# A change to a kernel

A Trainium2 kernel in raw Bass. Each change is traced through the code before it is run; then its result is given, and at the end why.

## The inputs

From the reference program:

~~~python
D_MODEL = 1024
BATCH = 1
SEQ = 512
DEPTH = 2
CHUNK = 64
EPS = 1e-6
NEG_INF = -1e30
ATTN_HEADS = 8
ATTN_KV_HEADS = 2
ATTN_GROUP = ATTN_HEADS // ATTN_KV_HEADS
ATTN_HEAD_DIM = 64
ATTN_WIDTH = ATTN_HEADS * ATTN_HEAD_DIM
ATTN_KV_WIDTH = ATTN_KV_HEADS * ATTN_HEAD_DIM
WINDOW = 128
WINDOW_CHUNKS = WINDOW // CHUNK
BAND = WINDOW_CHUNKS * CHUNK
NUM_BUCKETS = 32
MAX_DISTANCE = 128
POOL_WIDTH = D_MODEL // 2
POOL_WINDOWS = (2, 4, 8, 16)
POOL_GROUPS = len(POOL_WINDOWS)
POOL_GROUP_DIM = POOL_WIDTH // POOL_GROUPS
SSM_WIDTH = D_MODEL
SSM_HEAD_DIM = 64
SSM_HEADS = SSM_WIDTH // SSM_HEAD_DIM
SSM_GROUPS = 4
SSM_HEADS_PER_GROUP = SSM_HEADS // SSM_GROUPS
SSM_STATE = 128
SSM_CONV = 4
SSM_CHUNK = CHUNK
SSM_CONV_DIM = SSM_WIDTH + 2 * SSM_GROUPS * SSM_STATE
N_BRANCHES = 3
IN_WIDTH = sum(IN_SPLITS)
kernel_name = "hybrid_gated_streaming_block"
_drawn_inputs = setup_inputs
def setup_inputs(seed: int = 0) -> dict:
    key = jax.random.key(seed)
    ks = jax.random.split(key, 24)
    f32 = jnp.float32
    def nrm(k, shape, sc):
        return jax.random.normal(k, shape, f32) * sc
    dt0 = jnp.exp(jax.random.uniform(ks[12], (DEPTH, SSM_HEADS), f32, float(np.log(1e-3)), float(np.log(1e-1))))
    return {
        'x': nrm(ks[0], (BATCH, SEQ, D_MODEL), 1.0),
        'c': nrm(ks[1], (BATCH, D_MODEL), 1.0),
        'w_ada': nrm(ks[2], (DEPTH, D_MODEL, 3 * D_MODEL), 0.5 * D_MODEL ** -0.5),
        'b_ada': nrm(ks[3], (DEPTH, 3 * D_MODEL), 0.02),
        'norm_w': 1.0 + nrm(ks[4], (DEPTH, D_MODEL), 0.02),
        'w_in': nrm(ks[5], (DEPTH, D_MODEL, IN_WIDTH), D_MODEL ** -0.5),
        'rel_bias': nrm(ks[6], (NUM_BUCKETS, ATTN_HEADS), 0.5),
        'attn_sinks': nrm(ks[7], (DEPTH, ATTN_HEADS), 1.0),
        'pool_w': nrm(ks[8], (DEPTH, POOL_GROUPS, POOL_GROUP_DIM, POOL_GROUP_DIM), POOL_GROUP_DIM ** -0.5),
        'pool_scale': 1.0 + nrm(ks[9], (DEPTH, POOL_WIDTH), 0.1),
        'conv_w': nrm(ks[10], (DEPTH, SSM_CONV, SSM_CONV_DIM), SSM_CONV ** -0.5),
        'conv_b': nrm(ks[11], (DEPTH, SSM_CONV_DIM), 0.02),
        'dt_bias': dt0 + jnp.log(-jnp.expm1(-dt0)),
        'a_log': jnp.log(jax.random.uniform(ks[13], (DEPTH, SSM_HEADS), f32, 1.0, 16.0)),
        'd_skip': 1.0 + nrm(ks[14], (DEPTH, SSM_HEADS), 0.1),
        'ssm_norm_w': 1.0 + nrm(ks[15], (DEPTH, SSM_WIDTH), 0.02),
        'w_pa': nrm(ks[16], (DEPTH, ATTN_WIDTH, D_MODEL), ATTN_WIDTH ** -0.5),
        'w_pb': nrm(ks[17], (DEPTH, POOL_WIDTH, D_MODEL), POOL_WIDTH ** -0.5),
        'w_pc': nrm(ks[18], (DEPTH, SSM_WIDTH, D_MODEL), SSM_WIDTH ** -0.5),
        'w_out': nrm(ks[19], (DEPTH, D_MODEL, D_MODEL), D_MODEL ** -0.5),
        'final_norm_w': 1.0 + nrm(ks[20], (D_MODEL,), 0.02),
    }
def setup_inputs(seed=0):
    import zlib
    import numpy as np
    out = dict(_drawn_inputs(seed))
    spreads = {}
    factors = {'norm_w': 6.944,
     'rel_bias': 4.758,
     'attn_sinks': 8.0,
     'pool_scale': 4.02,
     'conv_b': 64.0,
     'd_skip': 200.0,
     'ssm_norm_w': 192.149,
     'final_norm_w': 27.304,
     'a_log': 2.864}
    for name, (base, spread) in spreads.items():
        noise = np.random.default_rng([zlib.crc32(name.encode()), seed]).standard_normal(out[name].shape)
        drawn = base * np.exp(spread * noise) if base else spread * noise
        out[name] = __import__('jax').numpy.asarray(drawn.astype(out[name].dtype))
    for name, factor in factors.items():
        out[name] = (out[name] * factor).astype(out[name].dtype)
    return out
~~~

## The kernel

This version passes the check below. Parts that the changes do not touch are left out, as marked.

~~~python
from contextlib import ExitStack
import numpy as np
import concourse.bass as bass
from concourse import mybir
F32 = mybir.dt.float32
F32R = mybir.dt.float32r
ALU = mybir.AluOpType
ACT = mybir.ActivationFunctionType
AX_X = mybir.AxisListType.X
ds = bass.ds
P = 128
SEQ, D, DEPTH = 512, 1024, 2
CHUNK = 64
PAIR = 2 * CHUNK
PAIRS = SEQ // PAIR
KT = D // P
# ... lines 17 to 23 left out
BT_ = PW // P
# ... lines 25 to 33 left out
U_QKV, U_GA, U_Z, U_XBC, U_MIX, U_B, U_C, U_OUT, COUPLES = 0, 3, 5, 9, 17, 29, 37, 45, 49
# ... lines 35 to 37 left out
WIDE = [(0, 0), (0, 1), (1, 0), (1, 1), (2, 0), (2, 1)]
QUARTERS = 4
HALF = SEQ // 2
FOLD = D // 32
OWN = (0, 3, 4, 3)
# ... lines 43 to 52 left out
    half = BUCKETS // 2
# ... lines 54 to 69 left out
def build(nc, x, c, w_ada, b_ada, norm_w, w_in, rel_bias, attn_sinks, pool_w, pool_scale, conv_w, conv_b, dt_bias,
# ... lines 71 to 80 left out
    with ExitStack() as ctx:
        def sb(name, shape, dt=F32):
            return ctx.enter_context(nc.sbuf_tensor(name, shape, dt))
        def sem(name):
            return ctx.enter_context(nc.semaphore(name))
        def sem2(name):
            return [sem(f"{name}{b}") for b in range(2)]
        x_tok = sb("x_tok", [P, PAIRS, D])
        h_hi = sb("h_hi", [P, KT, SEQ], F32R)
# ... lines 90 to 101 left out
        ident = sb("ident", [P, P])
# ... lines 103 to 105 left out
        gmul = sb("gmul", [P, KT])
# ... lines 107 to 120 left out
        buf_b = tmp[:, 5120:5632]
# ... lines 122 to 130 left out
        gate_row = nc.dram_tensor("gate_row", [D], F32).ap()
# ... lines 132 to 143 left out
        out_norm = zs[:, 0:2, :].rearrange("p a b -> p (a b)")
        g_log, g_inv, g_tmp = buf_r[:, 0:512], buf_x[:, 0:512], buf_x[:, 512:1024]
        main = [ctx.enter_context(nc.psum_tensor(f"main{b}", [P, SEQ], F32)) for b in range(2)]
        psA = ctx.enter_context(nc.psum_tensor("psA", [P, 1024], F32))
        psB = ctx.enter_context(nc.psum_tensor("psB", [P, 1024], F32))
        psC = ctx.enter_context(nc.psum_tensor("psC", [P, 1024], F32))
        psA_halves = psA[:, 0:512], psA[:, 512:1024]
        psC0, psC1 = psC[:, 0:512], psC[:, 512:1024]
        s_raw, s_split = sem2("raw_loaded"), sem2("w_split")
        s_rawx = [[sem(f"raw_wide_loaded{u}{half}") for half in range(2)] for u in range(3)]
        s_hi = sem2("w_hi_done")
        s_tile, s_evac = sem2("tile_product"), sem2("tile_evacuated")
        s_first, s_outp = sem("first_columns_of_out_rows"), sem2("out_product")
        s_gm, s_grw, s_gr, s_gw = sem("gate_columns"), sem("gate_row_written"), sem("gate_row_loaded"), sem2("w_gated")
        s_unf, s_xn, s_xnd, s_xnT = (sem("ada_unfolded"), sem("x_rows_scaled_by_act"), sem("x_rows_scaled_by_dve"),
# ... lines 159 to 175 left out
        s_gsl, s_gsu, s_gsm = sem2("gate_slab_loaded"), sem2("gate_slab_used"), sem("gate_summed")
# ... lines 177 to 180 left out
        rms = tuple(sem(f"rms_{n}") for n in ("mean", "root", "done", "spread"))
# ... lines 182 to 204 left out
        s_fw, s_u, s_out = sem("final_norm_row_loaded"), sem("final_weighted"), sem("out_written")
        s_fc = [sem(f"final_scaled{t}") for t in range(PAIRS)]
        s_dve, s_act = sem("dve_chain"), sem("act_chain")
# ... lines 208 to 216 left out
        q_mean, q_root, q_inv, q_tmp = sm[:, 2, 0:4], sm[:, 2, 4:8], sm[:, 3, 0:4], sm[:, 3, 4:8]
        def heads_of(buf, h, n):
            return buf.rearrange("p (h n) -> p h n", h=h, n=n)
        stage_x = xbc[:, 0:8, :].rearrange("p a b -> p (a b)").rearrange("p (t n) -> p t n", n=D)
# ... lines 221 to 237 left out
        wide_ps = [main[0][:, :], main[1][:, :], psA[:, 0:512], psA[:, 512:1024], psB[:, 0:512], psB[:, 512:1024]]
# ... lines 239 to 242 left out
        def cols_of(half):
            return slice(half * SEQ, (half + 1) * SEQ)
        def turned(k):
            return (psA, psC)[k // BT_][:, k % BT_ * HALF:(k % BT_ + 1) * HALF]
        def evac_count(l, t):
            return l * COUPLES + U_OUT + t + 1
        def norm_of(l, t):
            return (2, 3, 4, 4)[t] if l == 0 else (5, 5, 6, 7)[t]
        def h_count(l, k, half=0):
# ... lines 252 to 258 left out
        def w_bufs(l, u, b):
            if is_pre(l, u):
                i = 2 * u + b
                return couple_raw[u + 1][:, :, b * P:(b + 1) * P], wide_hi[i], wide_lo[i]
            if is_wide(l, u):
                i = 2 * u + b - 2
                return couple_raw[u][:, :, b * P:(b + 1) * P], wide_hi[i], wide_lo[i]
            if (l, u) == (0, 0):
                return couple_raw[0][:, :, b * P:(b + 1) * P], w_hi[:, b], w_lo[:, b]
            return raw[:, b], w_hi[:, b], w_lo[:, b]
        def part_count(l, u, half, b):
            if l == 0 and u < U_GA:
                return u + 1 + U_GA * half
            return halves_before(l, u) + half + 1
# ... lines 273 to 281 left out
        def _(sp):
            sp.dma_start(stage_e[0:KT, :], c.rearrange("b (a p) -> (b a) p", p=P)).then_inc(s_crow, 16)
            def quarter(q):
                n = D // QUARTERS
                for g in range(KT // 2):
# ... lines 287 to 290 left out
                    if q == 3:
                        for k in (2 * g, 2 * g + 1):
                            if k < OWN[1]:
                                sp.wait_ge(s_prod, PROD0[1] + k + 1)
                            else:
                                sp.wait_ge(s_adau, ADAQ0[1] + k - OWN[1] + (2 if k == KT - 1 else 1))
# ... lines 297 to 304 left out
            def load(l, u, b, w, col, kt=KT):
                if (l, u) == (0, U_GA):
                    for e in range(2):
                        sp.wait_ge(s_split[e], part_count(0, 0, 1, e))
                else:
                    sp.wait_ge(s_split[b], halves_before(l, u))
                sp.dma_start(raw[:, b, 0:kt, :], w[l, :, 0:kt, col:col + P]).then_inc(s_raw[b], 16)
            def load_out(l, k):
                u, b = U_OUT + k // 2, k % 2
                sp.wait_ge(s_split[b], halves_before(l, u))
# ... lines 315 to 321 left out
            for t in range(PAIRS):
                sp.dma_start(x_tok[:, t, :], x_t[:, t, :]).then_inc(s_xrow[t], 16)
# ... lines 324 to 347 left out
            for l in range(DEPTH):
# ... lines 349 to 387 left out
                for p in range(0, PAIRS):
                    u = p * MIX + U_MIX
                    if p == 0:
                        load(l, u, 0, w_in_t, p * P + COL_U)
                        load(l, u, 1, w_in_t, p * P + COL_GP)
                        load(l, u + 1, 0, w_in_t, COL_GL)
# ... lines 394 to 402 stand in the diff
                        load(l, u + 1 + m, 1, w_pa_t, (p * 2 + m) * P, BT_)
                    if p < PAIRS - 1:
                        load(l, u + MIX, 0, w_in_t, (p + 1) * P + COL_U)
# ... lines 406 to 414 left out
                def next_slab(l, half, k):
                    n = half * KT + k
                    if l + 1 < DEPTH:
                        sp.wait_ge(s_yz, (l + 1) * PAIRS)
                        if n >= 4:
                            sp.wait_ge(s_adau, ADA0 + n - 3)
                        ada_slab(half, k, n)
                for m in range(0, KT):
# ... lines 423 to 428 stand in the diff
                    if l == 0 and m in (2, 3):
                        u = m - 2
                        sp.wait_ge(s_y, PAIRS)
                        for half in range(2):
                            cut = slice(half * BT_, (half + 1) * BT_)
                            sp.dma_start(couple_raw[u + 1][:, cut, :], w_in_t[1, :, cut, u * 2 * P:(u + 1) * 2 * P]
                                         ).then_inc(s_rawx[u][half], 16)
                    next_slab(l, 1, m)
                    if m == 0:
                        sp.wait_ge(s_grw, (l + 1) * 16)
                        sp.wait_ge(s_yu, (l + 1) * PAIRS)
                        sp.dma_start(out_gate, gate_row.unsqueeze(0).broadcast_to([P, D])).then_inc(s_gr, 16)
                    if (l, m) == (DEPTH - 1, 1):
                        sp.wait_ge(s_yz, DEPTH * PAIRS)
                        sp.dma_start(out_norm, final_norm_w.unsqueeze(0).broadcast_to([P, D])).then_inc(s_fw, 16)
                for k in range(KT):
                    load_out(l, k)
            for t in range(PAIRS - 1):
                sp.wait_ge(s_fc[t], (1, 2, 1)[t])
                sp.dma_start(out_t[:, t, :], stage_x[:, t, :]).then_inc(s_out, 16)
            sp.wait_ge(s_fc[PAIRS - 1], 1)
            sp.dma_start(out_t[:, PAIRS - 1, cols_of(1)], stage_x[:, PAIRS - 1, cols_of(1)]).then_inc(s_out, 16)
            sp.wait_ge(s_out, 16 * (PAIRS + 1))
        @block.gpsimd
        def _(pool):
# ... lines 454 to 474 left out
            def split_half(l, u, b, half, kt=KT):
                raw_b, hi_b, lo_b = w_bufs(l, u, b)
                cut = slice(half * BT_, (half + 1) * BT_)
                pool.wait_ge(s_hi[b], part_count(l, u, half, b) if kt == KT else halves_before(l, u) + 2)
                nc.gpsimd.tensor_tensor(lo_b[:, cut, :], raw_b[:, cut, :], hi_b[:, cut, :].bitcast(F32), ALU.subtract
                                        ).then_inc(s_split[b], 2 * BT_ // kt)
            def split_pre(i):
                u, b, half = i // 4, i // 2 % 2, i % 2
                raw_b, hi_b, lo_b = w_bufs(1, u, b)
                cut = slice(half * BT_, (half + 1) * BT_)
                pool.wait_ge(s_hiw, i + 1)
                nc.gpsimd.tensor_tensor(lo_b[:, cut, :], raw_b[:, cut, :], hi_b[:, cut, :].bitcast(F32),
                                        ALU.subtract).then_inc(s_splitw, 1)
            def split(l, u, b, kt=KT):
                for half in range(kt // BT_):
                    split_half(l, u, b, half, kt)
# ... lines 491 to 500 left out
            for l in range(DEPTH):
# ... lines 502 to 521 left out
                for p in range(0, PAIRS):
                    u = p * MIX + U_MIX
                    split(l, u, 0)
                    split(l, u, 1)
                    for m in range(2):
                        split(l, u + 1 + m, 0)
                        split(l, u + 1 + m, 1, BT_)
                    pool.wait_ge(s_ysq, l * PAIRS + p + 1)
                    sq = buf_x.rearrange("p (g t n) -> p g t n", t=2, n=PAIR)
                    nc.gpsimd.tensor_tensor(sq[:, :, 0], sq[:, :, 0], sq[:, :, 1], ALU.add).then_inc(s_ysum, 1)
# ... lines 532 to 547 stand in the diff
        @block.tensor
        def _(pe):
            def mm(o, a, b_, start=True, stop=True):
                return nc.tensor.matmul(o, a, b_, start=start, stop=stop)
            def tile(l, u, b, rhs_hi, rhs_lo, k0=0, kt=KT, ready=None):
                _, hi_b, lo_b = w_bufs(l, u, b)
                ps = main[b] if (l, u) != (1, 2) else psA_halves[b]
                if (l, u) != (1, 2):
                    pe.wait_ge(s_evac[b], 1 if is_wide(l, u) else l * COUPLES + u)
                for k in range(kt):
                    if k % BT_ == 0:
                        pe.wait_ge(s_split[b], halves_before(l, u) + (k + BT_) * 2 // kt)
# ... lines 560 to 563 left out
                    last = mm(ps[:, :], lo_b[:, k, :], rhs_hi[:, k0 + k, :], False, k == kt - 1)
                last.then_inc(s_tile[b], 1)
            def out_product(l, k, t, half):
                b, tok = k % 2, slice(t * P, (t + 1) * P)
                cut = slice(half * BT_, (half + 1) * BT_)
                ps = out_ps[t][half]
                mm(ps, h_hi[:, k, tok], w_hi[:, b, cut, :], k == 0, False)
                mm(ps, h_hi[:, k, tok], w_lo[:, b, cut, :], False, False)
                return mm(ps, h_lo[:, k, tok], w_hi[:, b, cut, :], False, k == KT - 1)
            def out_ready(l, k, half):
                u, b = U_OUT + k // 2, k % 2
                pe.wait_ge(s_split[b], part_count(l, u, half, b))
# ... lines 576 to 585 stand in the diff
                        pe.wait_ge(s_unf, 8)
                    last = out_product(l, k, t, half)
                    if (k, t, half) == (KT - 3, PAIRS - 1, 0):
                        last.then_inc(s_first, 1)
                last.then_inc(s_tile[k % 2], 1)
            def out_end(l, ks, t, half):
                for k in ks:
                    out_ready(l, k, half)
# ... lines 594 to 613 left out
            nc.tensor.transpose(main[0][:, 0:KT], stage_e[0:KT, :], ident[0:KT, 0:KT]).then_inc(s_cT, 1)
# ... lines 615 to 624 left out
            def quarter_sums(q):
                pe.wait_ge(s_adau, ADAQ0[q + 1])
                for j in range(QUARTERS):
                    last = mm(quarter_ps[q][:, j:j + 1], quarter_acc[q % 2][:, j * P:(j + 1) * P],
                              ones[:, 0:1], q > 0, q > 0 or j == QUARTERS - 1)
                last.then_inc(s_adam, 1)
            def first_rows():
                pe.wait_ge(s_cact, 1)
                pe.wait_ge(s_ada[BY_PE[0] // 2], 32)
                for k in BY_PE:
                    for j in range(QUARTERS):
                        last = mm(quarter_ps[0][:, j:j + 1], quarter_slab[0][:, k, j * P:(j + 1) * P],
                                  fcol[:, k:k + 1], (k, j) == (BY_PE[0], 0), False)
                last.then_inc(s_adap, 1)
            def half_sums(half):
                pe.wait_ge(s_sel, 1)
                pe.wait_ge(s_afold, half + 1)
                mm(psB[:, half * SEQ:half * SEQ + FOLD], sel[:, :], folded[:, half, :]).then_inc(s_adam, 1)
            def small_tables():
                pe.wait_ge(s_small, 16 * N_SMALL)
                mm(psC1[0:HEADS, 0:BANDW], stage_rel, stage_hot)
                for i in range(KT):
                    for e in range(2):
# ... lines 648 to 665 stand in the diff
                for k in range(k0, KT):
                    pe.wait_ge(s_h, k + 1)
                    mm(wide_ps[i], hi_b[:, k, :], h_hi[:, k, :], False, False)
                    mm(wide_ps[i], hi_b[:, k, :], h_lo[:, k, :], False, False)
                    last = mm(wide_ps[i], lo_b[:, k, :], h_hi[:, k, :], False, k == KT - 1)
# ... lines 671 to 674 left out
            for l in range(DEPTH):
                last = nc.tensor.transpose(main[0][:, l * P:l * P + V_ROWS], stage_v[0:V_ROWS, l, :],
                                           ident[0:V_ROWS, 0:V_ROWS])
            last.then_inc(s_rT, 1)
            first_rows()
            spread(psC0, rms, 1)
            quarter_sums(0)
            pe.wait_ge(s_cols, 1)
# ... lines 683 to 690 stand in the diff
            def scores(l, p):
                pe.wait_ge(s_nm, l * PAIRS + p)
                for h in range(HEADS):
                    i, e, kv = h // 2, h % 2, h // GROUP
                    c0 = (e * BT_ + i) * P
                    rows = slice(e * HD, (e + 1) * HD)
                    k_t = qkv[rows, 4, :] if e == kv else k_swap[rows, :]
                    own = 2 * p * CHUNK
                    prev = max(own - CHUNK, 0)
                    q0 = qkv[rows, i, own:own + CHUNK]
                    q1 = qkv[rows, i, own + CHUNK:own + PAIR]
                    mm(psA[0:64, c0:c0 + 64], q0, k_t[:, own:own + CHUNK])
# ... lines 703 to 759 left out
            def pool_mm(l, p):
                pe.wait_ge(s_pool, l * PAIRS + p + 1)
                pe.wait_ge(s_stu, l * (PAIRS - 1) + min(p + 1, PAIRS - 1))
                mm(psC0, poolw[:, p, :], pooled).then_inc(s_pm, 1)
# ... lines 764 to 769 left out
            for l in range(DEPTH):
                if l > 0:
                    four = [(0, 0, main[0]), (0, 1, main[1]), (1, 0, psB[:, 0:512]), (1, 1, psB[:, 512:1024])]
                    def four_high(half, k, these):
                        tok = tokens(half)
                        pe.wait_ge(s_hhi, h_count(l, k, half))
                        for u, b, ps in these:
                            if (half, k) == (0, 0):
                                pe.wait_ge(s_evac[b], l * COUPLES - 1 + u)
# ... lines 779 to 789 left out
                    for half in range(2):
                        for k in range(KT):
# ... lines 792 to 794 left out
                            if (half, k) in ((0, KT - 3), (0, KT - 1)):
                                first = 0 if k < KT - 1 else BT_
                                pe.wait_ge(s_xn, PAIRS)
# ... lines 798 to 811 left out
                pe.wait_ge(s_evac[1], l * COUPLES + U_GA)
# ... lines 813 to 816 left out
                mm(psB[:, 0:FOLD], sel[:, :], folded[:, 2, :]).then_inc(s_gsm, 1)
# ... lines 818 to 821 left out
                mm(psC0[:, P:P + PAIRS * SH], ones[0:SH, 0:1].broadcast_to([SH, P]), buf_w[0:SH, 0:PAIRS * SH]).then_inc(s_dtT, 1)
# ... lines 823 to 836 left out
                for p in range(PAIRS):
# ... lines 838 to 852 left out
                    pool_mm(l, p)
                    h_tile(l, u + 2, 0)
                    tile(l, u + 2, 1, y_hi, y_lo, 0, BT_)
# ... lines 856 to 869 stand in the diff
                    for t in range(2):
                        for half in range(2):
                            out_end(l, (k,), t, half)
                for half in range(2):
                    out_end(l, range(KT - 2, KT), 2, half)
                if l + 1 < DEPTH:
                    pe.wait_ge(s_evac[0], evac_count(l, 1))
                    pe.wait_ge(s_evac[1], evac_count(l, 1))
                    pe.wait_ge(s_xn, 1)
                    pe.wait_ge(s_xnd, 1)
                    turn(0, range(KT))
                out_end(l, range(KT - 2, KT), 3, 0)
                if l + 1 < DEPTH:
                    pe.wait_ge(s_xn, 2)
                    pe.wait_ge(s_xnd, 2)
# ... lines 885 to 888 left out
        def _(act):
            def f(o, i, func, **kw):
                return nc.scalar.activation(o, i, func, **kw)
            def w_hi_half(l, u, b, half, kt=KT, free=None):
# ... lines 893 to 897 left out
                if u >= U_OUT:
                    act.wait_ge(s_gw[b], l * KT + 2 * (u - U_OUT) + half + 1)
# ... lines 900 to 903 left out
            def pre_hi(i):
                u, b, half = i // 4, i // 2 % 2, i % 2
                act.wait_ge(s_tile[1], U_OUT)
# ... lines 907 to 910 left out
            def w_hi_part(l, u, b, kt=KT):
                for half in range(kt // BT_):
                    w_hi_half(l, u, b, half, kt)
            squared = (misc[:, 0, :], misc[:, 1, :], buf_x[:, 0:512], buf_x[:, 512:1024], buf_d[:, 0:512],
                       buf_d[:, 512:1024], buf_b, buf_s[:, 512:1024])
            def square(l, t, half):
                act.wait_ge(s_evac[half], evac_count(l, t))
                f(squared[2 * t + half], x_tok[:, t, cols_of(half)], ACT.Square, scale=D ** -0.5,
                  accum_out=sm[:, 4, half * PAIRS + t:half * PAIRS + t + 1]).then_inc(s_sq, 1)
            def x_norm(t, cut):
                act.wait_ge(rms[2], norm_of(0, t))
                f(xn[:, t, cut], x_tok[:, t, cut], ACT.Copy, scale=q_inv[:, t:t + 1]).then_inc(s_xn, 1)
            def x_final(t, cut, weighted, done):
                act.wait_ge(rms[2], norm_of(DEPTH - 1, t))
                act.wait_ge(s_u, weighted)
                f(stage_x[:, t, cut], stage_x[:, t, cut], ACT.Copy, scale=q_inv[:, t:t + 1]).then_inc(done, 1)
            def seed(sems, n, cut=slice(0, PAIRS)):
                act.wait_ge(sems[0], n)
                f(q_root[:, cut], q_mean[:, cut], ACT.Sqrt).then_inc(sems[1], 1)
# ... lines 930 to 939 left out
            def x_square(t):
                act.wait_ge(s_xrow[t], 16)
                f(x_sq[t], x_tok[:, t, :], ACT.Square, scale=D ** -0.5, accum_out=sm[:, 4, t:t + 1]).then_inc(s_xsq, 1)
# ... lines 943 to 954 left out
            def h_high(l, k, half=0, tok=slice(0, SEQ)):
                act.wait_ge(s_h32, h_count(l, k, half))
                f(h_hi[:, k, tok], h_tmp[k % 4][:, tok], ACT.Identity, bias=mod[:, l, k:k + 1]).then_inc(s_hhi, 1)
# ... lines 958 to 986 left out
            for i, (u, b) in enumerate(WIDE):
                act.wait_ge(s_tile[b], u + 1)
                f(qkv[:, i], wide_ps[i], ACT.Copy).then_inc(s_evac[b], 1)
                if i < 2:
                    w_hi_part(0, U_GA, b)
            for l in range(DEPTH):
                lcol = cols[:, l]
                if l > 0:
                    def turned_high(half, k):
                        tok = tokens(half)
                        act.wait_ge(s_h32, h_count(l, k, half))
                        f(h_hi[:, k, tok], h_tmp[k % 4][:, tok], ACT.Copy).then_inc(s_hhi, 1)
# ... lines 999 to 1018 left out
                def evac(u, b, dst, func, kt=KT):
# ... lines 1020 to 1024 left out
                    f(dst, src, func).then_inc(s_evac[b], 1)
# ... lines 1026 to 1029 left out
                act.wait_ge(s_evac[0], l * COUPLES + 3)
# ... lines 1031 to 1047 left out
                def evac_z(j, b):
                    act.wait_ge(s_tile[b], l * COUPLES + j + (U_Z + 1))
                    f(at(zs, j * 2 + b), main[b][:, :], ACT.Silu).then_inc(s_evac[b], 1)
# ... lines 1051 to 1057 left out
                for p in range(0, PAIRS):
# ... lines 1059 to 1066 left out
                    def conv_silu(i):
                        b = i % 2
                        act.wait_ge(s_evac[b], l * COUPLES + p * 2 + (U_XBC + i // 2 + 1))
# ... lines 1070 to 1082 left out
                    f(buf_w, psB[:, :], ACT.Copy).then_inc(s_pTc, 1)
# ... lines 1084 to 1086 left out
                for p in range(0, PAIRS):
                    u = p * MIX + U_MIX
                    def sigmoid(m):
                        w_hi_part(l, u + (2 + m), 0)
                        act.wait_ge(s_tile[0], l * COUPLES + u + (2 + m))
                        act.wait_ge(s_evac[1], l * COUPLES + u + (1 + m))
                        f(gate, main[0][:, :], ACT.Sigmoid).then_inc(s_evac[0], 1)
                    w_hi_part(l, u, 1)
                    act.wait_ge(s_tile[0], l * COUPLES + u + 1)
                    f(u_sb[p], main[0][:, :], ACT.Copy).then_inc(s_evac[0], 1)
# ... lines 1097 to 1100 left out
                    if p < PAIRS - 1:
                        act.wait_ge(s_btr, l * (PAIRS - 1) + p + 1)
                        act.wait_ge(s_yb, l * PAIRS + p)
                        f(buf_b, psC1, ACT.Copy).then_inc(s_btk, 1)
# ... lines 1105 to 1111 left out
                    f(at(y_hi, p + BT_), buf_b, ACT.Copy).then_inc(s_ybh, 1)
                    sigmoid(1)
                    act.wait_ge(s_yn, l * PAIRS + p + 1)
                    f(g_log, psC1, ACT.Ln, bias=eps[:, 0:1]).then_inc(s_glog, 1)
                    act.wait_ge(s_glog, l * PAIRS + p + 1)
                    f(g_inv, g_log, ACT.Exp, scale=-0.5).then_inc(s_gseed, 1)
                def gate_tile(u):
                    act.wait_ge(s_tile[0], l * COUPLES + u + 1)
                    act.wait_ge(s_evac[1], l * COUPLES + u)
                    f(gate, main[0][:, :], ACT.Sigmoid).then_inc(s_evac[0], 1)
# ... lines 1122 to 1124 left out
                for m in range(0, BT_):
# ... lines 1126 to 1129 left out
                    w_hi_part(l, m + (U_B + 1), 1, BT_)
                for m in range(BT_, KT - 1):
                    gate_tile(m + U_B)
                    w_hi_part(l, m + (U_B + 1), 0)
                    w_hi_part(l, m + (U_B + 1), 1, BT_)
                gate_tile(U_C - 1)
                for b in range(2):
                    w_hi_part(l, U_C, b)
                for k in range(BT_, KT):
                    yc_hi(k)
                for m in range(0, KT - 1):
                    gate_tile(m + U_C)
# ... lines 1142 to 1152 stand in the diff
                for k in range(1, KT - 1):
                    if k > 1:
                        w_hi_part(l, U_OUT + k // 2, k % 2)
# ... lines 1156 to 1167 left out
                if l + 1 < DEPTH:
                    seed(rms, norm_of(l, 0), slice(0, 1))
                    square(l, 1, 1)
                    x_norm(0, cols_of(0))
                    seed(rms, norm_of(l, 1), slice(1, 2))
                    square(l, 2, 0)
                    x_norm(1, cols_of(0))
            l = DEPTH - 1
            square(l, 1, 1)
# ... lines 1177 to 1190 stand in the diff
        def _(dve):
            ch = Chain(dve, s_dve)
            tt, ts_, stt = nc.vector.tensor_tensor, nc.vector.tensor_scalar, nc.vector.scalar_tensor_tensor
            def mean_square(sems, summed, count, ps, cut=slice(0, PAIRS)):
                dve.wait_ge(summed, count)
                ts_(q_mean[:, cut], ps[:, cut], EPS, None, ALU.add).then_inc(sems[0], 1)
            def root_of(sems, n, cut=slice(0, PAIRS)):
                mean, inv, t_ = q_mean[:, cut], q_inv[:, cut], q_tmp[:, cut]
                dve.wait_ge(sems[1], n)
                ch.link(nc.vector.reciprocal(inv, q_root[:, cut]))
                ch.link(stt(t_, inv, -0.5, inv, ALU.mult, ALU.mult))
                ch.link(tt(t_, t_, mean, ALU.mult))
                stt(inv, t_, 1.5, inv, ALU.add, ALU.mult).then_inc(sems[2], 1)
            def use_rows(q, ks):
                for n, k in ks:
                    dve.wait_ge(s_ada[q % 2 * 4 + k // 2], (q // 2 + 1) * 32)
                    part = quarter_slab[q % 2][:, k]
                    done = ADAQ0[q] + n
                    if q > 0 and k == KT - 1:
                        dve.wait_ge(s_padd, PADD0[q + 1])
                        dve.wait_ge(s_adau, done)
                        tt(psC1, psC1, scaled[0], ALU.add).then_inc(s_adau, 1)
                        done += 1
                    if done:
                        dve.wait_ge(s_adau, done)
                    if n == 0:
                        ts_(psC1, part, fcol[:, k:k + 1], None, ALU.mult).then_inc(s_adau, 1)
                    else:
                        stt(psC1 if k < KT - 1 else quarter_acc[q % 2], part, fcol[:, k:k + 1], psC1, ALU.mult, ALU.add
                            ).then_inc(s_adau, 1)
            def use_slab(half, k, n):
                dve.wait_ge(s_ada[n % 4], 64 + (n // 4 + 1) * 16)
                if k == 0:
                    ts_(ada_acc[half], half_slab[n % 4], fcol[:, k:k + 1], None, ALU.mult).then_inc(s_adau, 1)
# ... lines 1225 to 1239 left out
            def half_mod(l, half):
                dve.wait_ge(s_adam, QUARTERS + half + 1)
                for r in range(4):
                    rows = slice(32 * r, 32 * r + 32)
                    nc.vector.tensor_copy(unfolded[rows, :], psB[rows, half * SEQ + r:half * SEQ + FOLD:4]).then_inc(s_unf, 1)
                dve.wait_ge(s_unf, 4 * (half + 1))
                modulation(l, unfolded[:, :], half * BT_, (half + 1) * BT_)
# ... lines 1247 to 1263 left out
            def add_out(l, t, half):
                if (t, half) == (PAIRS - 1, 1):
                    dve.wait_ge(s_tile[1], (l + 1) * COUPLES)
                else:
                    dve.wait_ge(s_outp[half], l * (PAIRS - half) + t + 1)
                tt(x_tok[:, t, cols_of(half)], x_tok[:, t, cols_of(half)], out_ps[t][half], ALU.add
                   ).then_inc(s_evac[half], 1)
            def mean_out(l, t0, t1):
                dve.wait_ge(s_sq, l * 2 * PAIRS + 2 * t1)
                stt(q_mean[:, t0:t1], sm[:, 4, t0:t1], EPS, sm[:, 4, PAIRS + t0:PAIRS + t1], ALU.add, ALU.add
                    ).then_inc(rms[0], 1)
            def x_norm(t):
                dve.wait_ge(rms[2], norm_of(0, t))
                dve.wait_ge(s_evac[1], evac_count(0, t))
                ts_(xn[:, t, cols_of(1)], x_tok[:, t, cols_of(1)], q_inv[:, t:t + 1], None, ALU.mult).then_inc(s_xnd, 1)
# ... lines 1279 to 1281 left out
            use_rows(0, ((0, 0), (1, 1)))
            mean_square(rms, s_xsq, PAIRS, sm[:, 4])
            root_of(rms, 1)
            use_rows(0, ((2, 4), (3, 5), (4, 6), (5, 7)))
            for q in range(QUARTERS):
# ... lines 1287 to 1289 left out
                if q == 0:
                    dve.wait_ge(rms[3], 1)
                    dve.wait_ge(s_xc, 2)
# ... lines 1293 to 1302 stand in the diff
            for l in range(DEPTH):
                nc.vector.tensor_copy(sink[:, l, :].rearrange("p (e i) -> p e i", e=2),
                                      sm[:, l, :].rearrange("p (i e) -> p e i", e=2))
            dve.wait_ge(s_ea0, 1)
            ch.link(ts_(hpar[:, 3, :], hpar[:, 3, :], -1.0, None, ALU.mult))
            for l in range(DEPTH):
# ... lines 1309 to 1345 left out
                tt(v, v, psC0[2 * SH:3 * SH, :], ALU.add).then_inc(s_dtx, 1)
                dve.wait_ge(s_dte, l + 1)
                ts_(u_, e_, 1.0, None, ALU.add).then_inc(s_dtu, 1)
# ... lines 1349 to 1369 left out
                for j in range(KT // 2):
                    for b in range(2):
                        dve.wait_ge(s_gsl[b], (l * (KT // 2) + j) * 16 + 16)
                        stt(gate_acc, gate_slab[b], fcol[:, ds(j * 2 + b, 1)], gate_acc, ALU.mult, ALU.add
# ... lines 1374 to 1376 left out
                dve.wait_ge(s_vT, l + 1)
                vt = psC1.rearrange("p (t n) -> p t n", n=P)
                nc.vector.tensor_copy(v_tok, vt)
# ... lines 1380 to 1386 stand in the diff
                       ).then_inc(s_gm, 1)
                dve.wait_ge(s_dtT, l + 1)
                nc.vector.tensor_copy(dtok[:, :, :].rearrange("p t h -> p (t h)"), psC0[:, 0:PAIRS * SH])
                nc.vector.tensor_copy(decb[:, :, :].rearrange("p c h -> p (c h)"), psC0[:, P:P + PAIRS * SH]
                                      ).then_inc(s_dtc, 1)
                for b in range(2):
                    dve.wait_ge(s_evac[b], l * COUPLES + U_Z)
                def conv_taps(p, i):
                    b = i % 2
                    dve.wait_ge(s_cv, l * CT + p * 4 + (i + 1))
                    for tap in range(CONV - 2, -1, -1):
# ... lines 1398 to 1403 left out
                        else:
                            ins.then_inc(s_evac[b], 1)
                def attention(p):
# ... lines 1407 to 1415 left out
                    tt(sm[:, 3, :], at(sink, l), sm[:, 0, :], ALU.subtract).then_inc(s_nm, 1)
# ... lines 1417 to 1446 left out
                def mix(p):
# ... lines 1448 to 1450 left out
                    def merge_a(m):
                        dve.wait_ge(s_pool, l * PAIRS + p + 1)
                        dve.wait_ge(s_tile[1], l * COUPLES + u + (2 + m))
                        dve.wait_ge(s_evac[0], l * COUPLES + u + (2 + m))
                        tt(at(merged, p * 2 + m), main[1][:, :], gate, ALU.mult).then_inc(s_evac[1], 1)
# ... lines 1456 to 1478 left out
                    dve.wait_ge(s_evac[0], l * COUPLES + u + 1)
# ... lines 1480 to 1487 left out
                    tt(pooled[:, 0:16], few, u_sb[p][:, 0:16], ALU.subtract).then_inc(s_pool, 1)
# ... lines 1489 to 1492 left out
                    if p < PAIRS - 1:
# ... lines 1494 to 1496 left out
                        else:
                            ch.link(tt(s_h, s_h, decb[:, p].unsqueeze(2).broadcast_to(per_head), ALU.mult))
                            tt(buf_s, buf_s, psC[:, :], ALU.add).then_inc(s_stu, 1)
# ... lines 1500 to 1511 left out
                    tt(xbc[:, 0:KT, tok], xbc[:, 0:KT, tok], zs[:, :, tok], ALU.mult).then_inc(s_yz, 1)
                    dve.wait_ge(s_pm, l * PAIRS + p + 1)
                    dve.wait_ge(s_evac[1], l * COUPLES + u + 1)
                    stt(buf_b, psC0, lcol[:, col_at(p + V_PSC)], pgate, ALU.mult, ALU.mult).then_inc(s_yb32, 1)
                    dve.wait_ge(s_ybh, l * PAIRS + p + 1)
                    tt(at(y_lo, p + BT_), buf_b, at(y_hi, p + BT_).bitcast(F32), ALU.subtract).then_inc(s_yb, 1)
# ... lines 1518 to 1522 left out
                    stt(g_tmp, psC1, EPS, g_tmp, ALU.add, ALU.mult).then_inc(s_gread, 1)
# ... lines 1524 to 1531 left out
                def merge(branch, m):
# ... lines 1533 to 1536 left out
                    dve.wait_ge(s_evac[0], l * COUPLES + u + 1)
                    tt(buf_r[:, 0:512], main[1][:, :], gate, ALU.mult).then_inc(s_evac[1], 1)
                    dve.wait_ge(s_evac[1], l * COUPLES + u + 1)
                    tt(at(merged, m), at(merged, m), buf_r[:, 0:512], ALU.add).then_inc(s_acc, 1)
                def yc_lo(k):
                    dve.wait_ge(s_ych, l * KT + k + 1)
                    stt(at(y_lo, k), at(xbc, k), lcol[:, ds(k + V_SNW, 1)], at(y_hi, k).bitcast(F32), ALU.mult,
                        ALU.subtract).then_inc(s_yc, 1)
                def merged_lo(k):
                    dve.wait_ge(s_mh, l * KT + k + 1)
                    tt(at(h_lo, k), at(merged, k), at(h_hi, k).bitcast(F32), ALU.subtract).then_inc(s_m, 1)
                def next_slab(half, k):
                    if l + 1 < DEPTH:
# ... lines 1550 to 1555 stand in the diff
                    merge(0, m)
                    next_slab(0, m)
                def next_fold(half):
                    if l + 1 < DEPTH:
                        dve.wait_ge(s_adau, ADA0 + (half + 1) * KT)
                        fold(ada_acc[half], big[:, 8 * SEQ:10 * SEQ], half, s_afold)
                for k in range(BT_, KT):
                    yc_lo(k)
                next_fold(0)
                def gate_out(k):
                    u, b = U_OUT + k // 2, k % 2
                    wait_raw(dve, l, u, b, 0)
                    for half in range(2):
# ... lines 1569 to 1596 stand in the diff
                if l + 1 < DEPTH:
                    mean_out(l, 0, 1)
                    add_out(l, 1, 1)
                    root_of(rms, norm_of(l, 0), slice(0, 1))
                    x_norm(0)
                    mean_out(l, 1, 2)
                    add_out(l, 2, 0)
                    root_of(rms, norm_of(l, 1), slice(1, 2))
# ... lines 1605 to 1632 stand in the diff
    import concourse.bacc as bacc
    from concourse.bass_utils import run_bass_kernel_spmd
    nc = bacc.Bacc("TRN2", target_bir_lowering=False, num_devices=1)
    windows = [2 << g for g in range(BT_)]
    given = {name: np.ascontiguousarray(inputs[name]) for name in _INS}
    given["onehot"] = bucket_onehot()
    given["inv_count"] = np.array([[1.0 / min(t + 1, w) for t in range(16)] for w in windows], np.float32)
# ... lines 1640 to 1648 left out
~~~

## The check

Each version is built for the chip and then run in the instruction-level simulator with its race detector on. The run must end, and the outputs must be finite and agree with the reference within bounds. A version can fail by a data race, a semaphore race, a deadlock, NaN or inf, wrong values, a read of memory that it has not written, or a refusal by the build. The simulator fills memory that was never written with NaN and refuses most reads of bytes that still belong to an earlier tile.

## Change 1, to the kernel above

~~~diff
--- before.py
+++ after.py
@@ -394,9 +394,6 @@
                         sp.wait_ge(s_rows_out, (l + 1) * 32)
                         sp.wait_ge(s_ya, (l + 1) * PAIRS)
                         decay_rows(0)
-                        sp.wait_ge(s_gm, 4 * (l + 1))
-                        with nc.allow_non_contiguous_dma("one row of 1024 values"):
-                            sp.dma_start(gate_row.rearrange("(k p) -> p k", p=P), gmul[:, :]).then_inc(s_grw, 16)
                     for m in range(2):
                         if p + m > 0:
                             load(l, u + 1 + m, 0, w_in_t, (p * 2 + m) * P + COL_GL)
@@ -423,6 +420,9 @@
                     load(l, m + U_B, 0, w_in_t, m * P + (COL_GL + D))
                     load(l, m + U_B, 1, w_pb_t, m * P, BT_)
                     next_slab(l, 0, m)
+                    if m == BT_:
+                        sp.wait_ge(s_gm, 5 * (l + 1))
+                        sp.dma_start(gate_row.rearrange("(k p) -> k p", p=P), buf_b[0:KT, 0:P]).then_inc(s_grw, 16)
                 for m in range(0, KT):
                     load(l, m + U_C, 0, w_in_t, m * P + (COL_GL + 2 * D))
                     load(l, m + U_C, 1, w_pc_t, m * P)
@@ -532,16 +532,16 @@
                 section(l, U_B, KT, BT_)
                 section(l, U_C, U_OUT - U_C)
                 for k in range(KT):
-                    split_half(l, U_OUT + k // 2, k % 2, 0)
-                    if l == 0 and k == KT - 1:
-                        split_pre(KT - 2)
-                    split_half(l, U_OUT + k // 2, k % 2, 1)
-                    if l == 0 and k > 0:
-                        split_pre(k - 1 if k < KT - 1 else k)
+                    split(l, U_OUT + k // 2, k % 2)
+                    if l == 0 and 0 < k < KT - 2:
+                        split_pre(k - 1)
+                if l == 0:
+                    for i in range(KT - 3, KT):
+                        split_pre(i)
             l = DEPTH - 1
             pool.wait_ge(s_fw, 16)
             for t, half in np.ndindex(PAIRS, 2):
-                if (t, half) != (0, 1):
+                if (t, half) != (0, 0) and t < PAIRS - 1:
                     pool.wait_ge(s_evac[half], evac_count(l, t))
                     nc.gpsimd.tensor_tensor(stage_x[:, t, cols_of(half)], x_tok[:, t, cols_of(half)],
                                             out_norm[:, cols_of(half)], ALU.mult).then_inc(s_u, 1)
@@ -576,10 +576,9 @@
                 pe.wait_ge(s_mh, l * KT + k + 1)
                 pe.wait_ge(s_m, l * KT + k + 1)
             def out_rows(l, k):
-                order = np.ndindex(PAIRS, 2) if k < KT - 3 else ((t, half) for half in range(2) for t in range(PAIRS))
-                for half in range(2):
-                    out_ready(l, k, half)
-                for t, half in order:
+                for half, t in np.ndindex(2, PAIRS):
+                    if t == 0:
+                        out_ready(l, k, half)
                     if (k, t) == (0, 2):
                         pe.wait_ge(s_evac[half], l * COUPLES + U_OUT)
                     if (k, t, half) == (0, 3, 0) and l + 1 < DEPTH:
@@ -648,18 +647,37 @@
                         last = mm(psC1[e * 64:(e + 1) * 64, 256 + 2 * i:258 + 2 * i],
                                   ident[0:SH, 2 * i + e:2 * i + e + 1].broadcast_to([SH, 64]), hpar[:, 2, :])
                 last.then_inc(s_ds, 1)
-            def wide_row(k, after_hi):
+            def wide_high(k):
                 for i, (u, b) in enumerate(WIDE):
                     pe.wait_ge(s_hi[b], part_count(0, u, k // BT_, b))
                     pe.wait_ge(s_hhi, k + 1)
                     mm(wide_ps[i], w_bufs(0, u, b)[1][:, k, :], h_hi[:, k, :], k == 0, False)
-                after_hi()
+            def wide_low_weights(k, tiles):
+                for i in tiles:
+                    u, b = WIDE[i]
+                    pe.wait_ge(s_split[b], part_count(0, u, k // BT_, b))
+                    mm(wide_ps[i], w_bufs(0, u, b)[2][:, k, :], h_hi[:, k, :], False, False)
+            def wide_low_rows(k):
                 for i, (u, b) in enumerate(WIDE):
                     pe.wait_ge(s_h, k + 1)
                     mm(wide_ps[i], w_bufs(0, u, b)[1][:, k, :], h_lo[:, k, :], False, False)
-                for i, (u, b) in enumerate(WIDE):
-                    pe.wait_ge(s_split[b], part_count(0, u, k // BT_, b))
-                    mm(wide_ps[i], w_bufs(0, u, b)[2][:, k, :], h_hi[:, k, :], False, False)
+            def wide_pair(q):
+                a, b = 2 * q, 2 * q + 1
+                tiles = range(len(WIDE) - 1 if q == 0 else len(WIDE))
+                wide_high(a)
+                wide_high(b)
+                wide_low_weights(a, tiles)
+                if q == 1:
+                    quarter_sums(q + 1)
+                wide_low_weights(b, tiles)
+                if q == 2:
+                    quarter_sums(q + 1)
+                wide_low_rows(a)
+                if q == 0:
+                    quarter_sums(q + 1)
+                wide_low_rows(b)
+                for k in (a, b):
+                    wide_low_weights(k, range(len(tiles), len(WIDE)))
             def wide_end(i, k0):
                 u, b = WIDE[i]
                 _, hi_b, lo_b = w_bufs(0, u, b)
@@ -683,8 +701,7 @@
             pe.wait_ge(s_xc, 2)
             pe.wait_ge(s_xca, 2)
             for q in range(QUARTERS - 1):
-                wide_row(2 * q, lambda: None)
-                wide_row(2 * q + 1, lambda: quarter_sums(q + 1))
+                wide_pair(q)
             for i in range(len(WIDE)):
                 wide_end(i, KT - 2)
             small_tables()
@@ -856,14 +873,16 @@
                     norm_mm(l, p)
                 pe.wait_ge(s_yb, (l + 1) * PAIRS)
                 for u in range(U_B, U_C):
+                    if u == U_B + 1:
+                        pe.wait_ge(s_gm, 5 * l + 4)
+                        nc.tensor.transpose(psB[0:KT, 512:512 + P], gmul[:, :], ident[:, :]).then_inc(s_gsm, 1)
                     h_tile(l, u, 0)
                     tile(l, u, 1, y_hi, y_lo, BT_, BT_)
                 for u in range(U_C, U_OUT):
+                    if l + 1 < DEPTH and u >= U_OUT - 2:
+                        half_sums(u - (U_OUT - 2))
                     h_tile(l, u, 0)
                     tile(l, u, 1, y_hi, y_lo, ready=s_yc if u == U_C else None)
-                if l + 1 < DEPTH:
-                    half_sums(0)
-                    half_sums(1)
                 for k in range(KT - 2):
                     out_rows(l, k)
                 for k in range(KT - 2, KT):
@@ -1142,11 +1161,13 @@
                     for b in range(2):
                         w_hi_part(l, m + (U_C + 1), b)
                 gate_tile(U_OUT - 1)
-                w_hi_part(l, U_OUT, 0)
                 def merged_hi(k):
                     act.wait_ge(s_acc, l * 2 * KT + k + (KT + 1))
                     f(at(h_hi, k), at(merged, k), ACT.Copy).then_inc(s_mh, 1)
-                for k in range(0, KT - 1):
+                merged_hi(0)
+                merged_hi(1)
+                w_hi_part(l, U_OUT, 0)
+                for k in range(2, KT - 1):
                     merged_hi(k)
                 w_hi_part(l, U_OUT, 1)
                 merged_hi(KT - 1)
@@ -1177,14 +1198,16 @@
             seed(rms, norm_of(l, 0), slice(0, 2))
             square(l, 2, 0)
             square(l, 2, 1)
-            seed(rms, norm_of(l, 2), slice(2, 3))
             act.wait_ge(s_xnd, 3)
             x_final(0, slice(0, D), 1, s_fc[0])
             square(l, 3, 0)
+            seed(rms, norm_of(l, 2), slice(2, 3))
+            x_final(1, cols_of(0), 2, s_fc[1])
             square(l, 3, 1)
             seed(rms, norm_of(l, 3), slice(3, 4))
             x_final(2, slice(0, D), 5, s_fc[2])
-            x_final(3, cols_of(0), 6, s_xn)
+            act.wait_ge(s_xnd, 4)
+            x_final(3, cols_of(0), 5, s_xn)
             act.wait_ge(s_xn, PAIRS + 1)
             act.dma_start(out_t[:, PAIRS - 1, cols_of(0)], stage_x[:, PAIRS - 1, cols_of(0)]).then_inc(s_out, 16)
         @block.vector
@@ -1293,10 +1316,12 @@
                     dve.wait_ge(s_xca, 2)
                 h_32(0, 2 * q)
                 h_32(0, 2 * q + 1)
+                own = tuple((k - OWN[q + 1], k) for k in range(OWN[q + 1], KT)) if q < QUARTERS - 1 else ()
+                use_rows(q + 1, own[:-1] if q == 0 else own)
                 h_low(0, 2 * q)
                 h_low(0, 2 * q + 1)
-                if q < QUARTERS - 1:
-                    use_rows(q + 1, tuple((k - OWN[q + 1], k) for k in range(OWN[q + 1], KT)))
+                if q == 0:
+                    use_rows(q + 1, own[-1:])
             dve.wait_ge(s_ds, 1)
             nc.vector.tensor_copy(stage_band, psC1[0:HEADS, 0:BANDW]).then_inc(s_bndc, 1)
             nc.vector.tensor_copy(dskip[:, :, :], psC1[:, 256:256 + 2 * KT].rearrange("p (i l) -> p l i", l=DEPTH))
@@ -1380,7 +1405,7 @@
                 nc.vector.tensor_copy(v_mix[0:64, :, :], vt[0:64, :, :])
                 nc.vector.tensor_copy(v_mix[64:128, 1:PAIRS, :], vt[64:128, 0:PAIRS - 1, :])
                 nc.vector.memset(v_mix[64:128, 0, :], 0.0).then_inc(s_vx, 1)
-                dve.wait_ge(s_gsm, l + 1)
+                dve.wait_ge(s_gsm, 2 * l + 1)
                 for r in range(4):
                     rows = slice(32 * r, 32 * r + 32)
                     tt(gmul[rows, :], psB[rows, r:FOLD:4], lcol[rows, V_BADA + 2 * KT:V_BADA + 3 * KT], ALU.add
@@ -1550,6 +1575,9 @@
                         use_slab(half, k, half * KT + k)
                 for m in range(0, BT_):
                     merge(0, m)
+                    if m == 1:
+                        dve.wait_ge(s_gsm, 2 * l + 2)
+                        nc.vector.tensor_copy(buf_b[0:KT, 0:P], psB[0:KT, 512:512 + P]).then_inc(s_gm, 1)
                     yc_lo(m)
                     next_slab(0, m)
                 for m in range(BT_, KT):
@@ -1569,28 +1597,33 @@
                         part = raw[:, b, half * BT_:(half + 1) * BT_, :]
                         tt(part, part, out_gate[:, cols_of(half)].rearrange("p (k n) -> p k n", n=P), ALU.mult
                            ).then_inc(s_gw[b], 1)
+                next_slab(1, 0)
                 for m in range(0, KT - 1):
+                    next_slab(1, m + 1)
+                    if m == KT - 2:
+                        next_fold(1)
+                        if l + 1 < DEPTH:
+                            half_mod(l + 1, 0)
                     merge(1, m)
-                    next_slab(1, m)
+                if l + 1 < DEPTH:
+                    half_mod(l + 1, 1)
                 dve.wait_ge(s_gr, (l + 1) * 16)
                 gate_out(0)
-                next_slab(1, KT - 1)
                 merged_lo(0)
-                next_fold(1)
                 gate_out(1)
-                if l + 1 < DEPTH:
-                    half_mod(l + 1, 0)
                 merge(1, KT - 1)
-                if l + 1 < DEPTH:
-                    half_mod(l + 1, 1)
-                merged_lo(1)
-                gate_out(2)
-                merged_lo(2)
-                gate_out(3)
-                for k in range(3, KT):
+                for k in range(1, 3):
                     merged_lo(k)
-                for k in range(4, KT):
-                    gate_out(k)
+                    gate_out(k + 1)
+                merged_lo(3)
+                merged_lo(4)
+                gate_out(4)
+                merged_lo(5)
+                gate_out(5)
+                merged_lo(6)
+                merged_lo(7)
+                gate_out(6)
+                gate_out(7)
                 add_out(l, 0, 0)
                 add_out(l, 0, 1)
                 add_out(l, 1, 0)
@@ -1605,28 +1638,30 @@
                     x_norm(1)
                     add_out(l, 2, 1)
             l = DEPTH - 1
-            def x_final(t, half, weighted):
-                dve.wait_ge(rms[2], norm_of(l, t))
-                dve.wait_ge(s_u, weighted)
-                ts_(stage_x[:, t, cols_of(half)], stage_x[:, t, cols_of(half)], q_inv[:, t:t + 1], None, ALU.mult
-                    ).then_inc(s_fc[t], 1)
+            def weigh(t, half):
+                dve.wait_ge(s_evac[half], evac_count(l, t))
+                dve.wait_ge(s_fw, 16)
+                tt(stage_x[:, t, cols_of(half)], x_tok[:, t, cols_of(half)], out_norm[:, cols_of(half)], ALU.mult
+                   ).then_inc(s_xnd, 1)
             add_out(l, 1, 1)
-            dve.wait_ge(s_evac[1], evac_count(l, 0))
-            dve.wait_ge(s_fw, 16)
-            tt(stage_x[:, 0, cols_of(1)], x_tok[:, 0, cols_of(1)], out_norm[:, cols_of(1)], ALU.mult).then_inc(s_xnd, 1)
+            weigh(0, 0)
             add_out(l, 2, 0)
             mean_out(l, 0, 2)
+            add_out(l, 2, 1)
             root_of(rms, norm_of(l, 0), slice(0, 2))
-            add_out(l, 2, 1)
-            x_final(1, 0, 2)
+            add_out(l, 3, 0)
             mean_out(l, 2, 3)
-            add_out(l, 3, 0)
-            x_final(1, 1, 3)
+            weigh(3, 0)
             add_out(l, 3, 1)
             root_of(rms, norm_of(l, 2), slice(2, 3))
+            dve.wait_ge(s_u, 3)
+            ts_(stage_x[:, 1, cols_of(1)], stage_x[:, 1, cols_of(1)], q_inv[:, 1:2], None, ALU.mult).then_inc(s_fc[1], 1)
             mean_out(l, 3, 4)
             root_of(rms, norm_of(l, 3), slice(3, 4))
-            x_final(3, 1, 7)
+            dve.wait_ge(rms[2], norm_of(l, 3))
+            dve.wait_ge(s_evac[1], evac_count(l, 3))
+            stt(stage_x[:, 3, cols_of(1)], x_tok[:, 3, cols_of(1)], q_inv[:, 3:4], out_norm[:, cols_of(1)], ALU.mult,
+                ALU.mult).then_inc(s_fc[3], 1)
 _INS = ["x", "c", "w_ada", "b_ada", "norm_w", "w_in", "rel_bias", "attn_sinks", "pool_w", "pool_scale", "conv_w",
         "conv_b", "dt_bias", "a_log", "d_skip", "ssm_norm_w", "w_pa", "w_pb", "w_pc", "w_out", "final_norm_w"]
 def kernel(**inputs):
~~~

### Trace

1. Hunks in order.
   - SP: the `gmul`→`gate_row` DMA moves from pair 0 to `m == BT_` of the U_B loop. It reads `buf_b[0:KT, 0:P]` under `s_gm >= 5 * (l + 1)`.
   - Pool: `split_pre` is deferred, and the final weighting covers fewer tiles (`s_u`).
   - PE: `out_rows` always runs half first. The wide rows go in pairs. A transpose of `gmul` goes into psB's second bank (`s_gsm`). `half_sums` moves into the U_C loop.
   - ACT: `merged_hi(0)` and `merged_hi(1)` come before `w_hi_part(l, U_OUT, 0)`. The tail order changes (`s_xnd`, `s_fc`).
   - DVE: `use_rows` moves ahead of `h_low`. The `s_gsm` count doubles. A copy into `buf_b` is added. Slabs, folds and `half_mod` move up, gate and merge order changes, and the tail is rewritten.

2. Gate counts. `s_gm` gets 4 increments from the `r` loop and 1 from the copy: 4, 5, then 9, 10. PE waits for `5 * l + 4` = 4, 9, and SP for 5, 10. `s_gsm` gets one from the fold matmul and one from the transpose. DVE waits for 1, 2, then 3, 4, in the order PE issues them. No printed count is off.

3. Gate operands. `gmul` is [128, 8], the identity [128, 128] and the output [8, 128] fp32: one bank's columns 512 to 639 of psB. DVE may read PSUM, and the DMA reads SBUF only. The row `(k p) -> k p` puts `gmul[p, k]` at `k*128+p`, as the old form did, and it is contiguous now, so the dropped allowance is not needed.

4. Can the transpose meet an old reader of psB? It follows `pe.wait_ge(s_yb, (l + 1) * PAIRS)`, met after DVE's last mix product, and DVE waited on `s_ybh` before that. The printed ACT readers after `s_ybh` use `main[0]` and psC1. Some mix lines are left out; nothing printed conflicts.

5. Is `buf_b` free at merge 1? Its last readers are the ACT copy (`s_ybh`) and DVE's `y_lo`, both behind DVE. Slab loads wait only for `s_yz`, which precedes the pair-3 write of `buf_b`, so slabs there would already have collided. The placement of `ada_acc` is left out. The next writers (`squared[6]`, and the next layer) come behind `s_gr`, which DVE awaits before `gate_out(0)`; SP issued that load after `s_grw`. The DMA's read is therefore ordered.

6. Does the moved SP wait stall? At m=4 SP waits for the copy after merge(0,1). That needs tiles U_B and U_B+1, whose loads are already issued, and the PE transpose, which precedes tile U_B+1. `s_grw` is awaited only later, at U_C m=0.

7. Slabs ahead of merges. At trip m DVE needs slab m+1 before merge(1,m). SP loads it after `load(l, U_C+m+1)`, which needs the split of U_C+m. ACT makes that high part after `gate_tile(U_C+m-1)`, which needs merge m-2. At m=6 this is merge 4, already done. The slot wait for n=15 is `ADA0 + 12`, met by slabs 0 to 11. No cycle.

8. `half_sums(0)` sits before tile U_OUT-2 and needs `s_afold` 1 from before U_C. DVE's `half_mod(l+1, 0)` waits for it before merge 6. `half_sums(1)` needs fold 2, issued before that merge, and DVE reads it after the merge. Bank psB[512:] was read by the `buf_b` copy, and later merges raised `s_evac[1]`, which PE's tiles awaited. `out_rows` still holds (0,3,0) behind `s_unf` 8.

9. `out_rows`: for k=0 the order is (half 0, t 0..3), then half 1. The waits at t=2 still name `s_evac[half]`. The mark at (5, 3, 0) falls where it did, since k=5 was already half first.

10. ACT and DVE at U_OUT. `gate_tile(U_OUT - 1)` waits for the final `h_tile`, so `merged_hi(0)` may overwrite `h_hi`. `gate_out(0)` does not need `merged_lo(0)`. `gate_out(4)` needs k=2's split and k=0's product, both supplied. `gate_out(6)` needs k=4's split and out row 2, supplied by `merged_lo(2)`. `merged_hi(7)` needs merge 7, which follows `gate_out(1)`. Pool gives `split_pre` 0 to 4, then 5 to 7: eight, in order. The lines placing `pre_hi` are left out, but deferral only blocks Pool later.

11. Wide pairs. All six tiles get rows 0 to 5 in three products each, with tile 5's low weights at q=0 done last. `quarter_sums(1)` comes after `wide_low_rows(0)`, which needs `h_low(0)`; DVE issues both `h_low` before the last own row, so both arrive. For q=1 and 2 PE waits only for `use_rows`, now ahead of `h_low`. The old order asked PE for all six low weights of row `2*q` first, so Pool's demands do not grow. `quarter_acc` alternates, and its previous reader is awaited through `s_adam` in the modulation part, whose lines are left out.

12. Final weighting. Pool gives (0,1), (1,0), (1,1), (2,0), (2,1): `s_u` 1 to 5. `x_final(0)` needs `s_u` 1 and `s_xnd` 3 (two from layer 0's `x_norm`, then `weigh(0, 0)`). `x_final(1)` needs 2, the DVE half of row 1 needs 3, and row 2 needs 5. Row 3 half 0 needs `s_xnd` 4 from `weigh(3, 0)`. `s_fc` becomes 1, 2, 1, 1, as SP awaits. `s_out` reaches 5*16.

13. Is `q_inv[:, 1:2]` visible to DVE's `ts_` now that the `rms[2]` wait is gone? The Trainium skill's Vector engine page warns that the DRAIN does not make a same-engine read after write safe. Here `root_of` for t=2 waits for `rms[1]` 6, which ACT raises after `x_final(0, ...)` awaited `rms[2]` 5. The dependency is carried through ACT.

14. Tail cycle? `mean_out(l, 2, 3)` needs squares through (2,1), which precede ACT's wait on `s_xnd` 3. Seed 6 needs square(3,0), hence add_out(3,0), which DVE does before `root_of`. Seed 7 follows square(3,1), and add_out(3,1) precedes its `mean_out`. The last `stt` waits for `rms[2]` 7 and `s_evac[1]`.

15. The changed counts close. The riskiest new access is the `buf_b` staging with its psB bank; `dve.wait_ge(s_gsm, 2 * l + 2)` and the `s_yb` wait close it on the printed lines. What remains is aliasing in left-out lines. A pass is forecast.

Verdict before the run: it passes the check (chance of passing: 82 in 100).

### Result

The version passed the check. It also gave the right result on a Trainium2 chip.

## Why change 1 passed

A near version failed with a data race:

~~~text
PsumBankConflict: PSUM bank conflict (core 0): PE WRITE(psC) and the earlier DVE READ(psC) both use PSUM bank 7, partitions 0-31, and nothing orders them: the earlier instruction is DVE instruction #317 and engine PE is only synchronized with DVE instructions through #315.
[cut]
~~~

From that version to this one:

~~~diff
--- before.py
+++ after.py
@@ -876,5 +876,5 @@
                     if u == U_B + 1:
                         pe.wait_ge(s_gm, 5 * l + 4)
-                        nc.tensor.transpose(psC1[0:KT, 0:P], gmul[:, :], ident[:, :]).then_inc(s_gsm, 1)
+                        nc.tensor.transpose(psB[0:KT, 512:512 + P], gmul[:, :], ident[:, :]).then_inc(s_gsm, 1)
                     h_tile(l, u, 0)
                     tile(l, u, 1, y_hi, y_lo, BT_, BT_)
@@ -1578,5 +1578,5 @@
                     if m == 1:
                         dve.wait_ge(s_gsm, 2 * l + 2)
-                        nc.vector.tensor_copy(buf_b[0:KT, 0:P], psC1[0:KT, 0:P]).then_inc(s_gm, 1)
+                        nc.vector.tensor_copy(buf_b[0:KT, 0:P], psB[0:KT, 512:512 + P]).then_inc(s_gm, 1)
                     yc_lo(m)
                     next_slab(0, m)
~~~

The fragile spot is the bank that takes the `gmul` transpose. Ahead of the `U_B` loop PE has waited for `pe.wait_ge(s_yb, (l + 1) * PAIRS)`. DVE raises `s_yb` at the `y_lo` subtraction, and only later in the same `mix` issues `stt(g_tmp, psC1, EPS, g_tmp, ALU.add, ALU.mult).then_inc(s_gread, 1)`. So `s_yb` does not cover that read. `pe.wait_ge(s_gm, 5 * l + 4)` does not either, since its four increments come before the mixes.

The near version wrote the transpose to `psC1[0:KT, 0:P]`. By allocation order psC1 is bank 7, which the message names. It reports a DVE read of psC, #317, with PE ordered only through #315. Likely #317 is that `stt` in the last pair. #315 may be the `y_lo` write or `merge_a(1)` of that pair, whose `s_evac[1]` PE's tile `U_B` awaits and whose call is left out; the message names neither line.

This version writes `psB[0:KT, 512:512 + P]`, bank 5, and DVE copies from there after `dve.wait_ge(s_gsm, 2 * l + 2)`. No printed reader of that bank is left unordered at this point.

The rule comes from the message and the Trainium skill's PSUM page: two engines on one bank and quadrant need an order, even at different columns. In the unchanged kernel no transpose stood there.

The trace in hindsight. The forecast was right. Step 4 decided it by asking which readers of psB the `s_yb` wait covers; steps 2 and 15 support it.

Step 4 is false in "met after DVE's last mix product": the `g_tmp` `stt` multiplies and reads psC1 after the `s_yb` increment. The slip is harmless only because the target is psB; in psC1 it is the very race.

Step 5 is false in "Slab loads wait only for `s_yz`": from n = 4 they also wait for `s_adau` at `ADA0 + n - 3`.

Steps 4, 5, 10 and 11 rested partly on left-out lines. The pass settles for the checker the doubts about psB's earlier readers, the `buf_b` aliasing and the `quarter_acc` reuse; the run on the chip gave the right result.

To carry over. When a new PE write is put into a shared PSUM tensor, find the last access, read or write, of that bank by each other engine and check that the semaphore PE waits for is raised on that access or on a later compute instruction of its engine, or behind a wait for one of these, not by an earlier instruction of the same block.
